# A change to a kernel

A Trainium2 kernel in raw Bass. Each change is traced through the code before it is run; then its result is given, and at the end why.

## The inputs

From the reference program:

~~~python
D_MODEL = 1024
BATCH = 1
SEQ = 256
DEPTH = 2
DEC_BATCH = 8
DEC_SEQ = 4
PAST_LEN = 1024
PAGE_SIZE = 128
N_HEADS = 16
N_KV_HEADS = 4
HEAD_DIM = D_MODEL // N_HEADS
Q_PER_KV = N_HEADS // N_KV_HEADS
IDX_HEADS = 16
IDX_DIM = 64
TOPK_MAX = 256
Q_BLOCK = 128
ATTN_SCALE = HEAD_DIM ** -0.5
INDEX_SCALE = (IDX_HEADS ** -0.5) * (IDX_DIM ** -0.5)
Q_COLS = N_HEADS * HEAD_DIM
KV_COLS = N_KV_HEADS * HEAD_DIM
QI_COLS = IDX_HEADS * IDX_DIM
IN_SPLITS = (Q_COLS, KV_COLS, KV_COLS, QI_COLS, IDX_DIM, IDX_HEADS)
IN_COLS = Q_COLS + 2 * KV_COLS + QI_COLS + IDX_DIM + IDX_HEADS
SSM_GROUP = 16
SSM_GROUPS = D_MODEL // SSM_GROUP
SSM_STATE = 64
DT_MIN = 0.001
DT_MAX = 0.1
D_FF = 2816
N_EXPERTS = 8
TOP_K_EXPERTS = 2
D_FF_EXPERT = 2816
N_ATTN_LAYERS = (DEPTH + 1) // 2
N_SSM_LAYERS = DEPTH // 2
RMS_EPS = 1e-6
kernel_name = "dsa_s5_hybrid_decode_step"
~~~

The reference program's inputs, by name, type and shape:

~~~text
x_prompt: float32 [1, 256, 1024]
x_sample: float32 [8, 4, 1024]
cache_k: float32 [1, 80, 128, 4, 64]
cache_v: float32 [1, 80, 128, 4, 64]
cache_kidx: float32 [1, 80, 128, 64]
state_s5_re: float32 [1, 8, 64, 64]
state_s5_im: float32 [1, 8, 64, 64]
page_table: int32 [8, 8]
attn_norm_g: float32 [1, 1024]
attn_w_in: float32 [1, 1024, 2640]
attn_g_q: float32 [1, 64]
attn_g_k: float32 [1, 64]
attn_g_kidx: float32 [1, 64]
attn_w_o: float32 [1, 1024, 1024]
dense_norm_g: float32 [1, 1024]
dense_w_gate: float32 [1, 1024, 2816]
dense_w_up: float32 [1, 1024, 2816]
dense_w_down: float32 [1, 2816, 1024]
s5_norm_g: float32 [1, 1024]
s5_w_in: float32 [1, 1024, 1024]
s5_a_re: float32 [1, 64, 64]
s5_a_im: float32 [1, 64, 64]
s5_log_dt: float32 [1, 64]
s5_b_re: float32 [1, 64, 64, 16]
s5_b_im: float32 [1, 64, 64, 16]
s5_c_re: float32 [1, 64, 16, 64]
s5_c_im: float32 [1, 64, 16, 64]
s5_d: float32 [1, 1024]
s5_w_glu: float32 [1, 1024, 2048]
moe_norm_g: float32 [1, 1024]
moe_w_router: float32 [1, 1024, 8]
moe_b_router: float32 [1, 8]
moe_w_gate: float32 [1, 8, 1024, 2816]
moe_w_up: float32 [1, 8, 1024, 2816]
moe_w_down: float32 [1, 8, 2816, 1024]
~~~

## The kernel

This version passes the check below. Parts that the changes do not touch are left out, as marked.

~~~python
import math
import numpy as np
import concourse.bass as bass
from concourse import mybir
P = 128
F32, F32R, BF16, I32 = mybir.dt.float32, mybir.dt.float32r, mybir.dt.bfloat16, mybir.dt.int32
ALU, ACT, AX = mybir.AluOpType, mybir.ActivationFunctionType, mybir.AxisListType
D, KD = 1024, 8
TP, NB, TS = 256, 8, 4
NS = NB * TS
T = TP + NS
BLK = [(0, 128), (128, 128), (256, NS)]
NPG, PG = 8, 128
PAST = NPG * PG
NKEY = PAST + NS
POOL = 80
H, G, HD = 16, 4, 64
TOPK_P, TOPK_S = 64, 256
IDX_SCALE = (16 ** -0.5) * (64 ** -0.5)
ATT_SCALE = HD ** -0.5
FF, NF = 2816, 22
NE = 8
SJ = 32
L = 128
EPS = 1e-6
NEG, GONE = -1.0e30, -3.0e38
CAP = 128
ROUNDS = 3
CH, UNIT, RING = 1024, 3072, 6
U_IN, U_WO, U_GU, U_DN, U_S5 = 0, 7, 10, 25, 33
# ... lines 31 to 36 stand in the diff
SLOT_USES = [len(range(s, NF, MSLOTS)) for s in range(MSLOTS)]
Y_BANKS = (0, 1, 2, 3, 4, 7)
def layout(parts):
    at, n = {}, 0
    for name, size in parts:
        at[name] = (n, size)
        n += size
    return at, n
CONST, NCONST = layout([("ident", 128), ("ones", 128), ("pair", 128), ("iota", 128), ("before", 128),
                        ("nc01", 512), ("wsel", 128), ("nmask", 32)])
CONSTB, NCONSTB = layout([("negid", 128), ("rows", 512)])
PARAM, NPARAM = layout([("g0", 8), ("g1", 8), ("g2", 8), ("g3", 8), ("gq", 1), ("dskip", 8), ("gk", 64),
                        ("gki", 64), ("br", 8), ("are", 32), ("aim", 32), ("ldt", 32), ("wr", 64)])
S5P, NS5P = layout([("bre", 512), ("bim", 512), ("s0", 512)])
A_CONST = 0
A_CONSTB = A_CONST + NCONST
A_PARAM = A_CONSTB + NCONSTB // 2
A_X = A_PARAM + NPARAM
A_XN = A_X + KD * T
# ... lines 56 to 62 stand in the diff
B_Q = B_KI + T
B_QB = B_Q + KD * T
B_KT = B_QB + NB * 64
B_KN = B_KT + 2 * T
B_VN = B_KN + 768
B_KIN = B_VN + 768
B_ST = B_KIN + 432
B_KV = B_ST + 128
B_PB = B_KV + 8192
N_PB = 4448
B_SC = B_PB + N_PB
B_SEL = B_SC + NKEY
B_SCP = B_SEL + NKEY // 2
B_SELP = B_SCP + 512
B_END = B_SELP + 256
D_H = A_PH
# ... lines 79 to 85 stand in the diff
S_S5P = S_XS + 2 * SJ * 32
S_END = S_S5P + NS5P
S_U = A_PH
S_AB = S_U + KD * T
S_G = S_AB + 1024
S_GS = S_G + 512
S_PO = S_GS + 512
# ... lines 93 to 95 left out
M_XN = A_PH
M_RT = M_XN + 3 * D
N_RT = 640
M_S = M_RT + N_RT
M_SG = M_S + 3 * CAP
M_ST = M_SG + 3 * CAP
M_SI = M_ST + T
M_H = M_SI + 2 * CAP
# ... lines 104 to 110 stand in the diff
def build(nc, dr):
    up = lambda n: (n + 31) // 32 * 32
    arena_at = up(nc.sbuf_base)
    arena = nc.alloc_sbuf_tensor("arena", [P, A_END], F32)
    ring_at = up(nc.sbuf_base)
# ... lines 116 to 121 stand in the diff
    counts = nc.alloc_sbuf_tensor("counts", [1, 1], I32)
    ps = nc.alloc_psum_tensor("ps", [P, 8, 512], F32)
    def v(off, *dims):
        n = math.prod(dims)
        a = arena[:, off:off + n]
        if len(dims) == 1:
            return a
        names = "abcdef"[:len(dims)]
        return a.rearrange(f"p ({' '.join(names)}) -> p {' '.join(names)}", **dict(zip(names, dims)))
# ... lines 131 to 137 left out
    def const(name):
# ... lines 139 to 146 left out
    ident, ones, pairsum, iota, before = (const(x) for x in ("ident", "ones", "pair", "iota", "before"))
# ... lines 148 to 153 left out
    x, xn, rstd = v(A_X, KD, T), v(A_XN, KD, T), v(A_RS, T)
    qi, qib = v(B_QI, KD, TP), v(B_QIB, NB, 2, 8, TS)
    kit, q, qb = v(B_KI, T), v(B_Q, KD, T), v(B_QB, NB, 2, 2, G, TS)
    kt = v(B_KT, 2, T)
    kn, vn, kin = v(B_KN, 3, 256), v(B_VN, 3, 256), v(B_KIN, 3, 144)
    st = v(B_ST, 128)
    kidx = v(B_KV, NB, PAST)
# ... lines 161 to 165 left out
    sc = v(B_SC, NKEY)
    sel = vb(B_SEL, NKEY)
    scp = v(B_SCP, 2, TP)
    selp = vb(B_SELP, 2, TP)
    hT, sg = v(D_H, NF, T), v(D_SG, 2, T)
    cs = v(D_CS, 2, SJ, L)
    ct = v(S_CT, 3, SJ, 32)
    bt = v(S_BT, 2, KD, 128)
    xs = v(S_XS, 2, SJ, NS)
# ... lines 175 to 179 left out
    xnat = v(M_XN, 3, D)
# ... lines 181 to 185 left out
    xg_hi, xg_lo, ht_hi, ht_lo = (part(x, k) for x, k in (("xg_hi", KD), ("xg_lo", KD), ("ht_hi", 2), ("ht_lo", 2)))
    wg_hi, wd_hi = part("wg_hi", 2), part("wd_hi", 2)
# ... lines 188 to 191 left out
    def sp_(i, n=1):
        return v(A_SP + SJ * i, n * SJ)
    (DT, LR, LI, MAG, KK, RED, SINT, COST, ABR, ABI, DEN, FR, FI, T1, T2, T3, T4, T5) = range(18)
    PWR, CARRY, LASTG, FIN, EPSC = 18, 20, 22, 24, 26
    def ringc(n, part):
        return ring[:, n % RING, part * CH:(part + 1) * CH].rearrange("p (k m) -> p k m", k=KD)
    def past_keys(b):
        if b // 2 in (0, 3):
            return v(B_KV + (b % 2) * 4096, 2, PAST)
        return ring[:, KV_SLOTS[b // 2][2 * (b % 2)], 0:2 * PAST].rearrange("p (a k) -> p a k", a=2)
    def past_values(b, j):
        if b // 2 in (0, 3):
            return v(B_KV + (b % 2) * 4096 + 2048 + j * 256, 256)
        slots = KV_SLOTS[b // 2]
# ... lines 206 to 220 stand in the diff
    def moe_slot_lo(s):
        return ring_lo[:, s, :] if s < RING else more_lo[:, s - RING, :]
    block = nc.Block()
    block.__enter__()
    def page(eng, b, j):
        i = b * NPG + j
        return eng.value_load(pages[0:1, i:i + 1], min_val=0, max_val=POOL - 1)
    def kv_place_free(eng, bp):
        if bp == 0:
            eng.wait_ge(S["idx"], 4)
        elif bp == 1:
# ... lines 232 to 244 stand in the diff
            sp.dma_start(ring[:, n % RING, :], dr["wpre"][n]).then_inc(S[f"ld{n % RING}"], 16)
        for n in range(U_WO):
            load_unit(n)
        for b in range(NB):
            if b % 2 == 0:
                kv_place_free(sp, b // 2)
            for j in range(NPG):
                r = page(sp, b, j)
                sp.dma_start(past_keys(b)[:, :, j * PG:(j + 1) * PG],
                             dr["ck"][bass.ds(r, 1)].rearrange("a p c k -> p (a c) k")
                             ).then_inc(S[f"k_in{b // 2}"], 16)
        sp.wait_ge(S["so_mm"], 3)
        for n in range(U_WO, U_WO + 6):
            load_unit(n)
        sp.wait_ge(S["so_mm"], 4)
        sp.dma_start(v(S_S5P, NS5P), dr["s5p"]).then_inc(S["s5p"], 16)
        for n in range(U_WO + 6, U_PRE):
            if n == U_S5 + 1:
                sp.wait_ge(S["tab"], 1)
                sp.dma_start(v(S_CT, 2, SJ, 32), dr["s5c"]).then_inc(S["s5c"], 16)
# ... lines 265 to 290 left out
        for i, (t0, nt) in enumerate(BLK):
            sp.wait_ge(S["fin_c"], 2 * (i + 1))
            sp.dma_start(dr["y"][t0:t0 + nt, :], v(M_XN, 3, D)[0:nt, i, :]).then_inc(S["out"], 16)
        sp.wait_ge(S["out"], 16 * 3)
        sp.wait_ge(S["act"], 16 * ACT_STORES)
    @block.tensor
    def _(pe):
        mm = nc.tensor.matmul
        def unit_in(n):
            pe.wait_ge(S[f"ld{n % RING}"], 16 * (n // RING + 1))
        def norm_sums(i):
            pe.wait_ge(S["sq"], i + 1)
            for k in range(KD):
                m = mm(ps[:, 7, 0:T], ones, xn[:, k, :], start=(k == 0), stop=(k == KD - 1))
            m.then_inc(S["ss"], 1)
        def project(out, chunk, i=None):
            for k in range(KD):
                if i is not None:
# ... lines 309 to 315 stand in the diff
                unit_in(c // 3)
            if c >= 4:
                pe.wait_ge(S["qi_ev"], c - 3)
            m = project(ps[:, c % 4, 0:T], ringc(c // 3, c % 3), 0 if c == 0 else None)
            m.then_inc(S["qi_mm"], 1)
            if c % 3 == 2:
                pe.wait_ge(S["qi_mm"], c + 1)
                pe.sem_inc(S["unit"], 1)
        for i, (t0, nt) in enumerate(BLK):
# ... lines 325 to 327 left out
            m.then_inc(S["ki_mm"], 1)
        pe.wait_ge(S["ki_mm"], 3)
        pe.sem_inc(S["unit"], 1)
        def q_chunk(c):
            n, part = U_IN + (CQ + c) // 3, (CQ + c) % 3
            unit_in(n)
            if c < 4:
                pe.wait_ge(S["qi_ev"], 4 + c + 1)
# ... lines 336 to 340 left out
                pe.sem_inc(S["unit"], 1)
# ... lines 342 to 345 left out
            nc.tensor.transpose(ps[:, 4, t0:t0 + nt], kin[0:nt, i, 0:128], ident[0:nt, 0:nt]).then_inc(S["ki_tr"], 1)
# ... lines 347 to 367 left out
        for part, (c0, nn) in enumerate(((0, 512), (512, 512), (1024, NS))):
# ... lines 369 to 386 left out
        pe.sem_inc(S["unit"], 2)
        for hf in range(2):
# ... lines 389 to 478 left out
        def s_values(bp):
            pe.wait_ge(S["sl_n"], bp + 1)
            pr = prob[bp % 2]
            for gi, blocks in enumerate(((0, 1, 2, 3), (4, 5, 6, 7), (8,))):
# ... lines 483 to 491 left out
                m.then_inc(S["st_mm"], 1)
            pe.wait_ge(S["st_c"], 3 * bp + 3)
            pe.wait_ge(S[f"v_in{bp}"], 16 * 2 * NPG)
            pt = probt[bp % 2]
            for b2 in range(2):
                for p in range(2):
                    col = 64 * b2 + 32 * p
                    o = ps[:, 3 * (bp % 2) + 2, 128 + col:128 + col + 32]
                    for j in range(9):
                        nk = 128 if j < 8 else NS
                        w = past_values(2 * bp + b2, j)[:, p * 128:(p + 1) * 128] if j < 8 else vn[0:NS, 2, p * 128:(p + 1) * 128]
                        m = mm(o, w, pt[0:nk, j, col:col + 32], start=(j == 0), stop=(j == 8))
            m.then_inc(S["so_mm"], 1)
        for bp in (0, 2):
            s_logits(bp)
            s_logits(bp + 1)
            s_values(bp)
            s_values(bp + 1)
        pe.wait_ge(S["so"], 4)
# ... lines 511 to 520 stand in the diff
        norm_sums(1)
        for f in range(NF):
# ... lines 523 to 532 stand in the diff
                    pe.sem_inc(S["unit"], 1)
        for mch in range(8):
            n = U_DN + mch
            unit_in(n)
            if mch >= 2:
                pe.wait_ge(S["dn"], mch - 1)
            w = ring[:, n % RING, 0:NF * 128].rearrange("p (k m) -> p k m", k=NF)
            for f in range(NF):
                if mch == 0:
                    pe.wait_ge(S["h"], f + 1)
                m = mm(ps[:, 6 + mch % 2, 0:T], w[:, f, :], hT[:, f, :], start=(f == 0), stop=(f == NF - 1))
            m.then_inc(S["dn_mm"], 1)
            pe.wait_ge(S["dn_mm"], mch + 1)
            pe.sem_inc(S["unit"], 1)
# ... lines 547 to 556 stand in the diff
                pe.sem_inc(S["unit"], 1)
        pe.wait_ge(S["bd"], 1)
        for part in range(2):
            if part:
                pe.wait_ge(S["bd"], 2)
            for mch in range(8):
                m = nc.tensor.transpose(ps[:, 2 * part + mch // 4, (mch % 4) * 128:(mch % 4) * 128 + 128],
                                        nbd[:, 4 * mch:4 * mch + 4].rearrange("p a b c -> p (a b c)"), ident)
            m.then_inc(S["bt_mm"], 1)
        pe.wait_ge(S["u"], 8)
        pe.wait_ge(S["bt"], 2)
        pe.wait_ge(S["ctn"], 1)
        def s_in(i):
# ... lines 570 to 572 left out
            if i >= 4:
                pe.wait_ge(S["pin"], i - 3)
            if i >= SJ + 4:
                pe.wait_ge(S["xs"], i - SJ - 3)
# ... lines 577 to 580 left out
        def s_out(i):
# ... lines 582 to 591 left out
            mm(o, ct[:, 1, j, :], pb[:, 0, :], start=False, stop=True).then_inc(S["y_mm"], 1)
# ... lines 593 to 597 left out
        pe.wait_ge(S["hs"], 1)
        for mch in range(8):
            for qd in range(4):
                j = 4 * mch + qd
                o = ps[32 * qd:32 * qd + 32, 6, mch * NS:(mch + 1) * NS]
                mm(o, ct[:, 0, j, :], xs[:, 0, j, :], start=True, stop=False)
                m = mm(o, ct[:, 1, j, :], xs[:, 1, j, :], start=False, stop=True)
        m.then_inc(S["ys_mm"], 1)
        pe.wait_ge(S["z"], 16)
        pe.wait_ge(S["zs"], 1)
        for mch in range(8):
            if mch >= 2:
                pe.wait_ge(S["glu"], mch - 1)
# ... lines 611 to 618 stand in the diff
        norm_sums(3)
        pe.wait_ge(S["xn"], 32)
        for i, (t0, nt) in enumerate(BLK):
            for k in range(KD):
                m = mm(ps[0:nt, 6, i * 8:i * 8 + 8], xn[:, k, t0:t0 + nt], wr[:, k, :], start=(k == 0), stop=(k == KD - 1))
        m.then_inc(S["rl_mm"], 1)
        for i, (t0, nt) in enumerate(BLK):
            for hf in range(2):
                b = 2 * i + hf
                if b == 0:
                    pe.wait_ge(S["glu"], 8)
                for k in range(4):
                    m = nc.tensor.transpose(ps[0:nt, b, k * 128:(k + 1) * 128], xn[:, 4 * hf + k, t0:t0 + nt], ident)
                m.then_inc(S["xt_mm"], 1)
        pe.wait_ge(S["route"], 1)
# ... lines 634 to 640 left out
        m.then_inc(S["pos_mm"], 1)
        def gather(n):
            pe.wait_ge(S["mS"], n + 1)
            for k in range(KD):
# ... lines 645 to 647 left out
                if k % 4 == 3:
                    m.then_inc(S["mg_mm"], 1)
        def expert(n):
            pe.wait_ge(S["xg_lo"], n * 2 + 2)
            def gate_up(j):
                if j == 2:
                    pe.wait_ge(S["macc"], n * 8 + 5)
                if j > 2:
                    pe.wait_ge(S["mh"], n * NF + (j - 2))
# ... lines 657 to 663 stand in the diff
                    mm(o, xg_hi[:, k, :], lo[:, c], start=False, stop=False)
                    m = mm(o, xg_lo[:, k, :], wg_hi[:, j % 2, c], start=False, stop=(k == KD - 1))
                m.then_inc(S["mgu"], 1)
            def turn(j):
                pe.wait_ge(S["mh"], n * NF + (j + 1))
                if j >= 2:
                    pe.wait_ge(S["ht_lo"], n * NF + (j - 1))
                nc.tensor.transpose(ps[:, 5 + j % 2, 0:CAP], he[:, j % 2, :], ident).then_inc(S["ht_mm"], 1)
            def down(j):
                pe.wait_ge(S["ht_lo"], n * NF + (j + 1))
                pe.wait_ge(S["wd_lo"], n * NF + (j + 1))
                if j == 0:
                    pe.wait_ge(S["macc"], n * 8 + 7)
                lo = moe_slot_lo(j % MSLOTS)[:, 2 * CH:3 * CH]
# ... lines 678 to 683 left out
                m.then_inc(S["unit"], 1)
# ... lines 685 to 707 left out
        pe.wait_ge(S["cnt"], 1)
# ... lines 709 to 712 left out
        pe.wait_ge(S["moe_end"], 1)
        for i, (t0, nt) in enumerate(BLK):
            for hf in range(2):
# ... lines 716 to 718 left out
                m.then_inc(S["fin_mm"], 1)
    @block.scalar
    def _(act):
        a = nc.scalar.activation
        cp = nc.scalar.copy
        eps = sp_(EPSC)[:, 0:1]
        def norm(i):
            a(xn.rearrange("p a b -> p (a b)"), x.rearrange("p a b -> p (a b)"), ACT.Square).then_inc(S["sq"], 1)
            act.wait_ge(S["ss"], i + 1)
# ... lines 728 to 735 stand in the diff
        act.wait_ge(S["s5a"], 1)
        a(sp_(MAG), sp_(LR), ACT.Exp).then_inc(S["s5b"], 1)
        act.wait_ge(S["s5a"], 2)
        a(sp_(SINT), sp_(RED), ACT.Sin)
        a(sp_(COST), sp_(T1), ACT.Sin).then_inc(S["s5b"], 1)
        act.wait_ge(S["z_bd"], 1)
        for c in range(8):
            act.wait_ge(S["qi_mm"], c + 1)
            b = ps[:, c % 4, :]
            cp(qi[:, c, :], b[:, 0:TP])
# ... lines 746 to 748 left out
            m.then_inc(S["qi_ev"], 1)
        for i, (t0, nt) in enumerate(BLK):
            act.wait_ge(S["ki_mm"], i + 1)
            if i:
                act.wait_ge(S["ki_ev"], i)
            cp(kin[0:nt, i, 0:64], ps[0:nt, 4 + i, 0:64])
            a(kin[0:nt, i, 128:144], ps[0:nt, 4 + i, 64:80], ACT.Copy, scale=IDX_SCALE)
            a(st[0:nt, 16:80], ps[0:nt, 4 + i, 0:64], ACT.Square, accum_out=st[0:nt, i:i + 1]).then_inc(S["ki_ev"], 1)
# ... lines 757 to 779 left out
        for hf in range(2):
# ... lines 781 to 808 left out
        def p_exp(i):
# ... lines 810 to 817 left out
            for g in range(G):
                m = a(v(B_PB + (i % 2) * 1024, G, 256)[:, g, 0:nk],
                      ps[:, 2 * (i % 2) + g // 2, (g % 2) * 256:(g % 2) * 256 + nk], ACT.Exp,
                      bias=stt[:, 4 + g:5 + g], scale=ATT_SCALE, accum_out=stt[:, 8 + g:9 + g])
# ... lines 822 to 833 left out
        def s_exp(bp):
            act.wait_ge(S["sl_mx"], bp + 1)
            if bp == 0:
                act.wait_ge(S["po_mm"], 8)
            if bp >= 2:
                act.wait_ge(S["st_mm"], 3 * (bp - 1))
            b = ps[:, 3 * (bp % 2):3 * (bp % 2) + 3, :].rearrange("p a b -> p (a b)")
            stt = st[:, 64 + 16 * (bp % 2):80 + 16 * (bp % 2)]
            a(prob[bp % 2], b[:, 0:NKEY], ACT.Exp, bias=stt[:, 1:2], scale=ATT_SCALE, accum_out=stt[:, 2:3]
              ).then_inc(S["sl_e"], 1)
        def s_turn(bp):
            for gi in range(3):
                k = 3 * bp + gi
                act.wait_ge(S["st_mm"], k + 1)
                if gi == 0 and bp >= 2:
                    act.wait_ge(S["so_mm"], bp - 1)
                pt = probt[bp % 2].rearrange("p a b -> p (a b)")
                if gi < 2:
                    cp(pt[:, gi * 512:gi * 512 + 512], ps[:, 6 + k % 2, :]).then_inc(S["st_c"], 1)
                else:
                    cp(pt[0:NS, 1024:1152], ps[0:NS, 6 + k % 2, 0:128]).then_inc(S["st_c"], 1)
        for bp in (0, 2):
            s_exp(bp)
# ... lines 857 to 874 stand in the diff
            cp(bt[:, part].rearrange("p a b -> p (a b)"),
               ps[:, 2 * part:2 * part + 2, :].rearrange("p a b -> p (a b)")).then_inc(S["bt"], 1)
        for i in range(2 * SJ + 8):
            if SJ <= i < 2 * SJ:
                act.wait_ge(S["pin"], i + 1)
                cp(xs[:, :, i - SJ, :], ps[:, i % 4, 0:2 * (L + NS)].rearrange("p (a t) -> p a t", a=2)[:, :, L:L + NS]
                   ).then_inc(S["xs"], 1)
            k = i - 2
            if 0 <= k < 2 * SJ:
                act.wait_ge(S["gs"], k + 1)
                if k == SJ:
                    act.wait_ge(S["carry"], 1)
                gv = v(S_GS + (k % 2) * 256, 2, L)
                cp(v(A_SP + SJ * LASTG, 2, SJ)[:, :, k % SJ], gv[:, :, L - 1]).then_inc(S["last"], 1)
            zi = i // 4 - 2
            if i % 4 == 3 and 0 <= zi < 16:
                act.wait_ge(S["zin"], zi + 1)
                bk, mch = zi // 8, zi % 8
# ... lines 893 to 899 stand in the diff
            a(v(S_G, 2, T)[:, mch % 2, :], ps[:, 2 + mch % 2, 0:T], ACT.Sigmoid).then_inc(S["gsg"], 1)
        act.dma_start(dr["s5p_out"], v(A_SP + SJ * FIN, 2 * SJ)).then_inc(S["act"], 16)
        for part in range(2):
            act.dma_start(dr["s5s_out"][part], v(S_PO, 2, SJ, NB)[:, part]).then_inc(S["act"], 16)
        act.wait_ge(S["glu"], 8)
        norm(3)
        for b in range(6):
            i, hf = b // 2, b % 2
            nt = BLK[i][1]
            act.wait_ge(S["xt_mm"], b + 1)
            m = cp(xnat[0:nt, i, hf * 512:(hf + 1) * 512], ps[0:nt, b, :])
        m.then_inc(S["xnat"], 1)
        act.wait_ge(S["rexp"], 1)
        lg = v(M_RT, 3, 8)
        for i in range(3):
            m = a(v(M_RT + 48, 3, 8)[:, i, :], lg[:, i, :], ACT.Exp, bias=v(M_RT + 72, 3, 8)[:, i, 0:1])
        m.then_inc(S["rexp"], 1)
        def gathered(n):
            for hf in range(2):
                act.wait_ge(S["mg_mm"], n * 2 + (hf + 1))
                cp(xg_hi[:, 4 * hf:4 * hf + 4, :].rearrange("p a b -> p (a b)"), ps[:, 5 + hf, :]
                   ).then_inc(S["xg_hi"], 1)
        def gate_up_high(n, j):
# ... lines 923 to 929 stand in the diff
            for j in range(NF + 1):
                if j < NF:
                    act.wait_ge(S["mgu"], n * NF + (j + 1))
                    if j > 1:
                        act.wait_ge(S["mh"], n * NF + (j - 1))
                    a(sil[:, j % 2, :], ps[:, j % 3, 0:CAP], ACT.Silu).then_inc(S["msil"], 1)
                if j >= 1:
                    act.wait_ge(S["ht_mm"], n * NF + j)
                    if j >= 3:
                        act.wait_ge(S["unit"], n * NF + (U_PRE + j - 2))
                    cp(ht_hi[:, (j - 1) % 2, :], ps[:, 5 + (j - 1) % 2, 0:CAP]).then_inc(S["ht_hi"], 1)
                if j + 2 < NF:
                    gate_up_high(n, j + 2)
                if j < NF:
                    if j >= 2:
                        act.wait_ge(S["unit"], n * NF + (U_PRE + j - 1))
                    cp(wd_hi[:, j % 2, :], moe_slot(j % MSLOTS)[:, 2 * CH:3 * CH]).then_inc(S["wd_hi"], 1)
                if j == 5:
                    act.wait_ge(S["mSt"], n + 1)
                    cp(gatedT, ps[:, 7, 0:T]).then_inc(S["mStc"], 1)
# ... lines 950 to 958 left out
        for b in range(6):
            i, hf = b // 2, b % 2
            nt = BLK[i][1]
            act.wait_ge(S["fin_mm"], b + 1)
            cp(xnat[0:nt, i, hf * 512:(hf + 1) * 512], ps[0:nt, Y_BANKS[b], :]).then_inc(S["fin_c"], 1)
    @block.vector
    def _(dve):
        V = nc.vector
        chained = [0]
        def link(ins):
            chained[0] += 1
            ins.then_inc(S["dve"], 1)
            dve.wait_ge(S["dve"], chained[0])
        V.memset(sp_(EPSC)[:, 0:1], EPS).then_inc(S["bias"], 1)
        link(V.memset(v(B_KN, B_KV - B_KN), 0.0))
        def norm(i):
            dve.wait_ge(S["rt"], i + 1)
            link(V.reciprocal(rstd, rstd))
# ... lines 977 to 983 stand in the diff
        def ts(o, a_, s1, op0, s2=None, op1=None):
            if op1 is None:
                link(V.tensor_scalar(sp_(o), sp_(a_), s1, None, op0))
            else:
                link(V.tensor_scalar(sp_(o), sp_(a_), s1, s2, op0, op1))
        def reduce_angle(o, src):
            big = 1.5 * 2.0 ** 23
            ts(T2, src, 1.0 / (2 * math.pi), ALU.mult, big, ALU.add)
            ts(T2, T2, big, ALU.subtract)
# ... lines 993 to 999 left out
        dve.wait_ge(S["s5b"], 1)
        link(V.tensor_tensor(sp_(LR), param("are"), sp_(DT), ALU.mult))
        V.tensor_tensor(sp_(LI), param("aim"), sp_(DT), ALU.mult).then_inc(S["s5a"], 1)
        dve.wait_ge(S["s5a"], 1)
# ... lines 1004 to 1006 left out
        dve.sem_inc(S["s5a"], 1)
# ... lines 1008 to 1033 left out
        for b2 in range(2):
            for r in range(2):
                dst = st[0:NS, :].rearrange("p (b r c t) -> p b r c t", b=2, r=2, c=8)[:, b2, r]
# ... lines 1037 to 1057 left out
        for hf in range(2):
# ... lines 1059 to 1064 left out
            dve.sem_inc(S["q_n"], 1)
# ... lines 1066 to 1106 left out
            V.tensor_scalar(stt[:, 4:8], stt[:, 0:4], ATT_SCALE, None, ALU.mult).then_inc(S["pl_mx"], 1)
# ... lines 1108 to 1129 left out
        V.tensor_scalar(sel[0:NS, :], sc[0:NS, :], -2.0e38, None, ALU.is_gt).then_inc(S["sel"], 1)
        def s_max(bp):
            stt = st[:, 64 + 16 * (bp % 2):80 + 16 * (bp % 2)]
            b = ps[:, 3 * (bp % 2):3 * (bp % 2) + 3, :].rearrange("p a b -> p (a b)")
            dve.wait_ge(S["sl_mm"], bp + 1)
            link(V.tensor_reduce(stt[:, 0:1], b[:, 0:NKEY], AX.X, ALU.max, negate=True))
            V.tensor_scalar(stt[:, 1:2], stt[:, 0:1], ATT_SCALE, None, ALU.mult).then_inc(S["sl_mx"], 1)
            dve.wait_ge(S["sl_e"], bp + 1)
            link(V.reciprocal(stt[:, 3:4], stt[:, 2:3]))
            V.tensor_scalar(prob[bp % 2], prob[bp % 2], stt[:, 3:4], None, ALU.mult).then_inc(S["sl_n"], 1)
        def s_done(bp):
            dve.wait_ge(S["so_mm"], bp + 1)
            for r in range(2):
                o = slice(64 * r, 64 * r + 64)
                for b2 in range(2):
                    t0 = TP + (2 * bp + b2) * TS
                    src = ps[o, 3 * (bp % 2) + 2, 128 + 64 * b2:192 + 64 * b2].rearrange(
                        "q (p r g t) -> q p r g t", p=2, r=2, g=G)[:, :, r]
                    dst = xn[o, :, t0:t0 + TS].rearrange("q (p g) t -> q p g t", p=2)
                    m = V.tensor_copy(dst, src)
            m.then_inc(S["so"], 1)
        for bp in (0, 2):
            s_max(bp)
# ... lines 1153 to 1187 stand in the diff
        frb = sp_(FR).unsqueeze(2).broadcast_to([P, SJ, 16])
        fib = sp_(FI).unsqueeze(2).broadcast_to([P, SJ, 16])
        for part in range(2):
            V.tensor_tensor(t1, nbim if part else nbre, frb, ALU.mult)
            link(V.tensor_tensor(t2, nbre if part else nbim, fib, ALU.mult))
            if part:
                dve.wait_ge(S["bt_mm"], 1)
            for g2 in range(2):
                o = slice(64 * g2, 64 * g2 + 64)
                link(V.tensor_tensor(nbd[o, :, g2, :], t1[o], t2[o], ALU.add if part else ALU.subtract))
            dve.sem_inc(S["bd"], 1)
        dve.wait_ge(S["s5c"], 16)
        link(V.tensor_scalar(ct[:, 2], ct[:, 0], -1.0, None, ALU.mult))
        V.tensor_scalar(ct[:, 1], ct[:, 1], -1.0, None, ALU.mult).then_inc(S["ctn"], 1)
        link(V.memset(v(A_SP + SJ * CARRY, 2 * SJ), 0.0))
        carry = v(A_SP + SJ * CARRY, 2, SJ)
# ... lines 1204 to 1221 left out
        def sum_in(i):
            ab, gin = v(S_AB + (i % 2) * 512, 2, 2, L), v(S_G + (i % 2) * 256, 2, L)
# ... lines 1224 to 1227 left out
            V.tensor_tensor(gin[:, 1], ab[:, 0, 1], ab[:, 1, 0], ALU.subtract).then_inc(S["gin"], 1)
        def scan(i):
            j = i % SJ
            gin, gs = v(S_G + (i % 2) * 256, 2, L), v(S_GS + (i % 2) * 256, 2, L)
# ... lines 1232 to 1237 left out
            V.tensor_tensor_scan(gs[:, 1], mg, gin[:, 1], carry[:, 1, j:j + 1], ALU.mult, ALU.add).then_inc(S["gs"], 1)
# ... lines 1239 to 1266 left out
        dve.wait_ge(S["gs"], 2 * SJ)
        for t in range(TS):
            hr, hi = (s0[:, 0], s0[:, 1]) if t == 0 else (xv[:, 0, :, :, t - 1], xv[:, 1, :, :, t - 1])
            for part in range(2):
                V.tensor_tensor(ta, hi if part else hr, abr, ALU.mult)
                link(V.tensor_tensor(tb, hr if part else hi, abi, ALU.mult))
                link(V.tensor_tensor(ta, ta, tb, ALU.add if part else ALU.subtract))
                link(V.tensor_tensor(xv[:, part, :, :, t], xv[:, part, :, :, t], ta, ALU.add))
        dve.sem_inc(S["hs"], 1)
        for zi in range(14, 16):
            z_in(zi)
        dve.wait_ge(S["y_mm"], 64)
        dve.wait_ge(S["po_out"], 64)
        link(V.tensor_copy(v(S_PO, 2, SJ, NB), xv[:, :, :, :, TS - 1]))
        dve.wait_ge(S["ys_mm"], 1)
        dve.wait_ge(S["z"], 16)
# ... lines 1283 to 1289 stand in the diff
            V.tensor_tensor(x[:, mch, :], x[:, mch, :], sgm, ALU.add).then_inc(S["glu"], 1)
        norm(3)
        R = lambda k: v(M_RT + 24 * k, 3, 8)
        lg, selm, ex, mx, gt, eq, comb, pos = (R(k) for k in range(8))
        link(V.memset(v(M_RT, N_RT), 0.0))
        dve.wait_ge(S["rl_mm"], 1)
        for i, (t0, nt) in enumerate(BLK):
            link(V.tensor_tensor(lg[0:nt, i, :], ps[0:nt, 6, i * 8:i * 8 + 8], param("br")[0:nt, :], ALU.add))
# ... lines 1298 to 1308 left out
        V.tensor_tensor(selm, gt, eq, ALU.add).then_inc(S["route"], 1)
        dve.wait_ge(S["route"], 1)
        link(V.tensor_scalar(mx, mx, -1.0, None, ALU.mult))
        dve.sem_inc(S["rexp"], 1)
# ... lines 1313 to 1326 left out
        V.tensor_copy(counts[0:1, 0:1], v(M_RT + 216, 1)[0:1, :]).then_inc(S["cnt"], 1)
        dve.wait_ge(S["cnt"], 1)
        dve.wait_ge(S["act"], 16 * ACT_STORES)
        dve.wait_ge(S["xnat"], 1)
        posr, selr, comr = (v(M_RT + o, 80) for o in (240, 320, 400))
        def select(n):
# ... lines 1333 to 1337 left out
                                    comr[0:nt, bass.ds(c, 1)], ALU.is_equal, ALU.mult)
            m.then_inc(S["mS"], 1)
        def gathered(n):
            for hf in range(2):
                dve.wait_ge(S["xg_hi"], n * 2 + (hf + 1))
                k = slice(4 * hf, 4 * hf + 4)
                V.tensor_tensor(xg_lo[:, k, :], ps[:, 5 + hf, :].rearrange("p (a b) -> p a b", a=4), xg_hi[:, k, :],
# ... lines 1345 to 1354 stand in the diff
            for j in range(NF + 1):
                if j < NF:
                    dve.wait_ge(S["msil"], n * NF + (j + 1))
                    if j >= 2:
                        dve.wait_ge(S["ht_mm"], n * NF + (j - 1))
                    V.tensor_tensor(he[:, j % 2, :], sil[:, j % 2, :], ps[:, j % 3, CAP:2 * CAP], ALU.mult
                                    ).then_inc(S["mh"], 1)
                if j >= 1:
                    dve.wait_ge(S["ht_hi"], n * NF + j)
                    if j >= 3:
                        dve.wait_ge(S["unit"], n * NF + (U_PRE + j - 2))
                    V.tensor_tensor(ht_lo[:, (j - 1) % 2, :], ps[:, 5 + (j - 1) % 2, 0:CAP], ht_hi[:, (j - 1) % 2, :],
                                    ALU.subtract).then_inc(S["ht_lo"], 1)
                if j + 2 < NF:
                    gate_up_low(n, j + 2)
                if j == 6:
                    dve.wait_ge(S["mSt"], n + 1)
                    select(n + 1)
            dve.wait_ge(S["unit"], n * NF + (U_PRE + NF))
            V.tensor_copy(yn, ps[:, 3:5, :].rearrange("p a b -> p (a b)")
                          ).then_inc(S["my"], 1)
            gathered(n + 1)
            for k in range(KD):
                dve.wait_ge(S["msc_mm"], n * KD + (k + 1))
                V.tensor_tensor(x[:, k, :], x[:, k, :], ps[:, SCATTER_BANKS[k % 4], 0:T], ALU.add
                                ).then_inc(S["macc"], 1)
        dve.sem_inc(S["macc"], KD)
# ... lines 1382 to 1385 left out
        more = dve.value_load(counts[0:1, 0:1], min_val=0, max_val=T)
        with dve.If(more > CAP):
            with dve.Fori(NE, ROUNDS * NE) as n:
                expert(n)
        V.memset(v(M_RT, 1), 0.0).then_inc(S["moe_end"], 1)
    @block.gpsimd
    def _(pool):
# ... lines 1393 to 1399 stand in the diff
                pool.dma_start(kidx[:, b, j * PG:(j + 1) * PG],
                               dr["cki"][bass.ds(r, 1)].rearrange("a p k -> p (a k)")).then_inc(S["kidx"], 16)
        for b in range(NB):
            if b % 2 == 0:
                kv_place_free(pool, b // 2)
            for j in range(NPG):
# ... lines 1406 to 1411 stand in the diff
            if i >= 2:
                pool.wait_ge(S["y_mm"], i - 1)
            gs = v(S_GS + (i % 2) * 256, 2, L)
            g.tensor_tensor(v(S_PO + (i % 2) * 512, 2, 2, L), gs.unsqueeze(1).broadcast_to([P, 2, 2, L]),
                            cs[:, :, j].unsqueeze(2).broadcast_to([P, 2, 2, L]), ALU.mult).then_inc(S["po_out"], 1)
        def expert(n):
            for j in range(NF):
                pool.wait_ge(S["wd_hi"], n * NF + (j + 1))
                c = slice(2 * CH, 3 * CH)
                g.tensor_tensor(moe_slot_lo(j % MSLOTS)[:, c], moe_slot(j % MSLOTS)[:, c], wd_hi[:, j % 2, :],
                                ALU.subtract).then_inc(S["wd_lo"], 1)
        with pool.Fori(0, NE) as n:
            expert(n)
        pool.wait_ge(S["cnt"], 1)
# ... lines 1426 to 1454 left out
def lay_out(i):
# ... lines 1456 to 1472 left out
    wo = f["attn_w_o"][0][np.concatenate(order)]
# ... lines 1474 to 1480 left out
    for k in range(8):
        dn = wd[:, 128 * k:128 * k + 128].reshape(NF, P, 128).transpose(1, 0, 2).reshape(P, NF * 128)
# ... lines 1483 to 1491 left out
    for src, part in ((mg, 0), (mu, 1)):
# ... lines 1493 to 1522 left out
    sc = np.zeros((2, 2, 64, SJ, 2, 16), np.float32)
# ... lines 1524 to 1531 left out
def kernel(**inputs):
# ... lines 1533 to 1536 left out
    dr = {k: nc.dram_tensor(k, a.shape, mybir.dt.from_np(a.dtype), kind="ExternalInput").ap() for k, a in arrays.items()}
    for k, shape in OUTS.items():
        dr[k] = nc.dram_tensor(k, shape, F32, kind="ExternalOutput").ap()
# ... lines 1540 to 1544 left out
    sp = r["s5p_out"].reshape(2, 64, 2, SJ).transpose(2, 3, 0, 1).reshape(2, 1, 1, 64, 64)
    ss = r["s5s_out"].reshape(2, 2, 64, SJ, NB).transpose(0, 4, 3, 1, 2).reshape(2, 1, NB, 64, 64)
# ... lines 1547 to 1551 left out
~~~

## The check

Each version is built for the chip and then run in the instruction-level simulator with its race detector on. The run must end, and the outputs must be finite and agree with the reference within bounds. A version can fail by a data race, a semaphore race, a deadlock, NaN or inf, wrong values, a read of memory that it has not written, or a refusal by the build. The simulator fills memory that was never written with NaN and refuses most reads of bytes that still belong to an earlier tile.

## Change 1, to the kernel above

~~~diff
--- before.py
+++ after.py
@@ -31,6 +31,7 @@
 U_PRE = 41
 MSLOTS = 8
 KV_SLOTS = {1: (4, 5, 0), 2: (1, 2, 3)}
+C_GU, C_U, C_GL, C_END = 8, 52, 60, 76
 CQI, CKI, CQ, CK, CV = 0, 8, 9, 17, 19
 ACT_STORES = 12
 SCATTER_BANKS = (2, 3, 4, 7)
@@ -56,7 +57,7 @@
 A_RS = A_XN + KD * T
 A_SP = A_RS + T
 N_SP = 40 * SJ
-A_PH = A_SP + N_SP
+A_PH = (A_SP + N_SP + 7) // 8 * 8
 B_QI = A_PH
 B_QIB = B_QI + KD * TP
 B_KI = B_QIB + NB * 64
@@ -79,7 +80,8 @@
 D_SG = D_H + NF * T
 D_CS = D_SG + 2 * T
 D_TMP = D_CS + 2 * SJ * L
-D_END = D_TMP + SJ * L
+D_XH = D_TMP + SJ * L
+D_END = D_XH + KD * T
 S_CT = D_CS + 2 * SJ * L
 S_BT = S_CT + 3 * SJ * 32
 S_XS = S_BT + 2 * KD * 128
@@ -104,7 +106,7 @@
 M_YN = M_H + 2 * CAP
 SPLIT, NSPLIT = layout([("xg_hi", KD * CAP), ("xg_lo", KD * CAP), ("ht_hi", 2 * CAP), ("ht_lo", 2 * CAP),
                         ("wg_hi", 4 * CH), ("wd_hi", 2 * CH)])
-M_SPLIT = M_YN + D
+M_SPLIT = (M_YN + D + 7) // 8 * 8
 M_RING = M_SPLIT + NSPLIT
 M_END = M_RING + (MSLOTS - RING) * UNIT
 A_END = max(B_END, D_END, S_END, M_END)
@@ -116,6 +118,10 @@
     ring = nc.alloc_sbuf_tensor("ring", [P, RING, UNIT], F32)
     split = nc.alloc_sbuf_tensor_at("split", [P, NSPLIT], F32R, offset=arena_at + 4 * M_SPLIT, align_bytes=4)
     ring_lo = nc.alloc_sbuf_tensor_at("ring_lo", [P, RING, UNIT], F32R, offset=ring_at)
+    chunk_hi = nc.alloc_sbuf_tensor("chunk_hi", [P, 2, CH], F32R)
+    xn_lo_at = nc.alloc_sbuf_tensor_at("xn_lo", [P, KD, T], F32R, offset=arena_at + 4 * A_XN, align_bytes=4)
+    xn_hi_at = nc.alloc_sbuf_tensor_at("xn_hi", [P, KD, T], F32R, offset=arena_at + 4 * D_XH, align_bytes=4)
+    z_hi_at = nc.alloc_sbuf_tensor_at("z_hi", [P, KD, T], F32R, offset=arena_at + 4 * S_U, align_bytes=4)
     more_lo = nc.alloc_sbuf_tensor_at("more_lo", [P, MSLOTS - RING, UNIT], F32R, offset=arena_at + 4 * M_RING,
                                       align_bytes=4)
     pages = nc.alloc_sbuf_tensor("pages", [1, NB * NPG], I32)
@@ -206,15 +212,15 @@
         if b % 2 == 0:
             return ring[:, slots[1], j * 256:(j + 1) * 256]
         return ring[:, slots[j // 4], 2048 + (j % 4) * 256:2304 + (j % 4) * 256]
-    names = """const xin pages ld0 ld1 ld2 ld3 ld4 ld5 moe_in0 moe_in1 moe_in2 moe_in3 moe_in4 moe_in5 moe_in6 moe_in7
-        moe_in8 moe_in9 moe_in10 unit sq ss rt xn bias qi_mm qi_ev z_bd ki_mm ki_ev ki_rt kin ki_tr ki_tc
-        kidx idx relu wrep wr_mm wsel sc_mm sc sel q_mm q_ev q_sq q_ss q_rt q_st q_n qb kv_mm kv_ev kv_rt
-        kv_v kn kt_mm kt pi_mm pi_relu pi_acc selp pl_mm pl_mx pl_e pl_n pt_mm pt_c po_mm po k_in0 k_in1
-        k_in2 k_in3 v_in0 v_in1 v_in2 v_in3 sl_mm sl_mx sl_e sl_n st_mm st_c so_mm so wo_mm wo gu_mm gsil h
-        dn_mm dn s5p s5c s5a s5b tab u_mm u bd bt_mm bt ctn xg_hi xg_lo wg_hi wg_lo wd_hi wd_lo ht_mm ht_hi
-        ht_lo bu_mm pin gin gs po_out y_mm zin z last carry xs hs ys_mm zs_in zs gl_mm gsg glu xt_mm xnat
-        rl_mm route pos_mm rexp cnt mS mSt mStc mg_mm mgu msil mh my msc_mm macc moe_end fin_mm fin_c out
-        dve act""".split()
+    names = """const ld0 ld1 ld2 ld3 ld4 ld5 moe_in0 moe_in1 moe_in2 moe_in3 moe_in4 moe_in5 moe_in6 moe_in7 moe_in8
+        moe_in9 moe_in10 unit sq ss rt xn bias qi_mm qi_ev z_bd ki_mm ki_ev ki_rt kin ki_tr ki_tc kidx idx
+        relu wrep wr_mm wsel sc_mm sc sel q_mm q_ev q_sq q_ss q_rt q_st q_n qb kv_mm kv_ev kv_rt kv_v kn
+        kt_mm kt pi_mm pi_relu pi_acc selp pl_mm pl_mx pl_e pl_n pt_mm pt_c po_mm po k_in0 k_in1 k_in2 k_in3
+        v_in0 v_in1 v_in2 v_in3 sl_mm sl_mx sl_e sl_n st_mm st_c so_mm so wo_mm wo gu_mm gsil h dn_mm dn s5p
+        s5c s5a s5b tab u_mm u bd bt_mm bt ctn chunk_hi chunk_lo xn_hi xn_lo rot xg_hi xg_lo wd_hi wd_lo
+        ht_mm ht_hi ht_lo bu_mm pin gin gs po_out y_mm zin z last carry xs hs ys_mm zs_in zs gl_mm gsg glu
+        xt_mm xnat rl_mm route pos_mm rexp cnt mS mSt mStc mg_mm mgu msil mh my msc_mm macc moe_end fin_mm
+        fin_c out dve act""".split()
     S = {n: nc.alloc_semaphore(n) for n in names}
     def moe_slot(s):
         return ring[:, s, :] if s < RING else v(M_RING + (s - RING) * UNIT, UNIT)
@@ -232,13 +238,21 @@
             eng.wait_ge(S["unit"], 7)
         elif bp == 3:
             eng.wait_ge(S["so_mm"], 1)
+    def split_chunk(c):
+        if c < C_GU:
+            return U_WO + c // 3, c % 3, "wo_mm", c + 1
+        if c < C_U:
+            return U_GU + (c - C_GU) // 3, (c - C_GU) % 3, "gu_mm", c - C_GU + 1
+        if c < C_GL:
+            return U_S5 + (c - C_U) // 3, (c - C_U) % 3, "u_mm", c - C_U + 1
+        return U_S5 + (8 + c - C_GL) // 3, (8 + c - C_GL) % 3, "gl_mm", c - C_GL + 1
     @block.sync
     def _(sp):
         sp.dma_start(arena[:, A_PARAM:A_PARAM + NPARAM], dr["params"]).then_inc(S["const"], 16)
         sp.dma_start(arena[:, A_CONST:A_CONST + NCONST], dr["consts"]).then_inc(S["const"], 16)
         sp.dma_start(arena[:, A_CONSTB:A_CONSTB + NCONSTB // 2], dr["constsb"]).then_inc(S["const"], 16)
-        sp.dma_start(arena[:, A_X:A_X + KD * T], dr["xt"]).then_inc(S["xin"], 16)
-        sp.dma_start(pages[0:1, :], dr["page_table"]).then_inc(S["pages"], 16)
+        sp.dma_start(arena[:, A_X:A_X + KD * T], dr["xt"]).then_inc(S["const"], 16)
+        sp.dma_start(pages[0:1, :], dr["page_table"]).then_inc(S["const"], 16)
         def load_unit(n):
             if n >= RING:
                 sp.wait_ge(S["unit"], n - RING + 1)
@@ -309,7 +323,19 @@
                     pe.wait_ge(S["xn"], KD * i + k + 1)
                 m = mm(out, chunk[:, k, :], xn[:, k, :], start=(k == 0), stop=(k == KD - 1))
             return m
-        pe.wait_ge(S["const"], 48)
+        def project_split(out, c, run=None, hi=xn_hi_at):
+            n, part, _, _ = split_chunk(c)
+            pe.wait_ge(S["chunk_lo"], c + 1)
+            lo = ring_lo[:, n % RING, part * CH:(part + 1) * CH]
+            for k in range(KD):
+                if run is not None:
+                    pe.wait_ge(S["xn_lo"], KD * run + k + 1)
+                w = slice(k * 128, (k + 1) * 128)
+                mm(out, chunk_hi[:, c % 2, w], hi[:, k, :], start=(k == 0), stop=False)
+                mm(out, lo[:, w], hi[:, k, :], start=False, stop=False)
+                m = mm(out, chunk_hi[:, c % 2, w], xn_lo_at[:, k, :], start=False, stop=(k == KD - 1))
+            return m
+        pe.wait_ge(S["const"], 80)
         norm_sums(0)
         for c in range(8):
             if c % 3 == 0:
@@ -511,10 +537,9 @@
         pe.wait_ge(S["po"], 8)
         for mch in range(8):
             n, part = U_WO + mch // 3, mch % 3
-            unit_in(n)
             if mch >= 4:
                 pe.wait_ge(S["wo"], mch - 3)
-            project(ps[:, mch % 4, 0:T], ringc(n, part)).then_inc(S["wo_mm"], 1)
+            project_split(ps[:, mch % 4, 0:T], mch, 0 if mch == 0 else None).then_inc(S["wo_mm"], 1)
             if part == 2 or mch == 7:
                 pe.wait_ge(S["wo_mm"], mch + 1)
                 pe.sem_inc(S["unit"], 1)
@@ -523,10 +548,9 @@
             for w in range(2):
                 c = 2 * f + w
                 n, part = U_GU + c // 3, c % 3
-                unit_in(n)
                 if f >= 3:
                     pe.wait_ge(S["h"], f - 2)
-                m = project(ps[:, 3 * w + f % 3, 0:T], ringc(n, part), 1 if c == 0 else None)
+                m = project_split(ps[:, 3 * w + f % 3, 0:T], C_GU + c, 1 if c == 0 else None)
                 m.then_inc(S["gu_mm"], 1)
                 if part == 2 or c == 2 * NF - 1:
                     pe.wait_ge(S["gu_mm"], c + 1)
@@ -547,10 +571,9 @@
         norm_sums(2)
         for mch in range(8):
             n, part = U_S5 + mch // 3, mch % 3
-            unit_in(n)
             if mch >= 2:
                 pe.wait_ge(S["u"], mch - 1)
-            m = project(ps[:, 4 + mch % 2, 0:T], ringc(n, part), 2 if mch == 0 else None)
+            m = project_split(ps[:, 4 + mch % 2, 0:T], C_U + mch, 2 if mch == 0 else None)
             m.then_inc(S["u_mm"], 1)
             if part == 2:
                 pe.wait_ge(S["u_mm"], mch + 1)
@@ -611,8 +634,8 @@
             for w in range(2):
                 c = 8 + 2 * mch + w
                 n, part = U_S5 + c // 3, c % 3
-                unit_in(n)
-                project(ps[:, 2 * w + mch % 2, 0:T], ringc(n, part)).then_inc(S["gl_mm"], 1)
+                project_split(ps[:, 2 * w + mch % 2, 0:T], C_GL + 2 * mch + w, 3 if mch + w == 0 else None, z_hi_at
+                              ).then_inc(S["gl_mm"], 1)
                 if part == 2:
                     pe.wait_ge(S["gl_mm"], 2 * mch + w + 1)
                     pe.sem_inc(S["unit"], 1)
@@ -657,7 +680,7 @@
                 lo = moe_slot_lo(j % MSLOTS)[:, 0:2 * CH]
                 for k in range(KD):
                     if k % 4 == 0:
-                        pe.wait_ge(S["wg_lo"], n * (2 * NF) + (2 * j + k // 4 + 1))
+                        pe.wait_ge(S["chunk_lo"], n * (2 * NF) + (C_END + 2 * j + k // 4 + 1))
                     c = slice(k * 256, (k + 1) * 256)
                     o = ps[:, j % 3, 0:256]
                     mm(o, xg_hi[:, k, :], wg_hi[:, j % 2, c], start=(k == 0), stop=False)
@@ -728,8 +751,17 @@
             if i:
                 act.wait_ge(S["xn"], KD * i)
             a(rstd, ps[:, 7, 0:T], ACT.Sqrt, bias=eps, scale=1.0 / D).then_inc(S["rt"], 1)
-        act.wait_ge(S["xin"], 16)
-        act.wait_ge(S["const"], 48)
+        def chunk_high(c):
+            n, part, _, _ = split_chunk(c)
+            act.wait_ge(S[f"ld{n % RING}"], 16 * (n // RING + 1))
+            if c >= 2:
+                _, _, sem, count = split_chunk(c - 2)
+                act.wait_ge(S[sem], count)
+            cp(chunk_hi[:, c % 2, :], ring[:, n % RING, part * CH:(part + 1) * CH]).then_inc(S["chunk_hi"], 1)
+        def input_high(dst):
+            for k in range(KD):
+                cp(dst[:, k, :], xn[:, k, :]).then_inc(S["xn_hi"], 1)
+                act.wait_ge(S["const"], 80)
         act.wait_ge(S["bias"], 1)
         norm(0)
         a(sp_(DT), param("ldt"), ACT.Exp).then_inc(S["s5b"], 1)
@@ -857,18 +889,35 @@
             s_exp(bp + 1)
             s_turn(bp)
             s_turn(bp + 1)
+        chunk_high(0)
+        chunk_high(1)
+        act.wait_ge(S["so"], 4)
+        act.wait_ge(S["po"], 8)
+        input_high(xn_hi_at)
+        for c in range(2, C_GU + 2):
+            chunk_high(c)
         act.wait_ge(S["wo"], 8)
         act.wait_ge(S["act"], 16 * 9)
         norm(1)
+        act.wait_ge(S["xn"], KD * 2)
+        input_high(xn_hi_at)
         for f in range(NF):
+            for w in range(2):
+                if C_GU + 2 * f + w + 2 < C_U:
+                    chunk_high(C_GU + 2 * f + w + 2)
             act.wait_ge(S["gu_mm"], 2 * f + 1)
             if f >= 2:
                 act.wait_ge(S["h"], f - 1)
             a(sg[:, f % 2, :], ps[:, f % 3, 0:T], ACT.Silu).then_inc(S["gsil"], 1)
+        chunk_high(C_U)
+        chunk_high(C_U + 1)
         act.wait_ge(S["dn"], 8)
         norm(2)
+        act.wait_ge(S["xn"], KD * 3)
+        input_high(xn_hi_at)
         for mch in range(8):
             act.wait_ge(S["u_mm"], mch + 1)
+            chunk_high(C_U + mch + 2)
             cp(u[:, mch, :], ps[:, 4 + mch % 2, 0:T]).then_inc(S["u"], 1)
         for part in range(2):
             act.wait_ge(S["bt_mm"], part + 1)
@@ -893,7 +942,13 @@
                 a(xn[:, mch, bk * L:(bk + 1) * L], v(S_Z, 2, L)[:, zi % 2, :], ACT.Gelu_apprx_tanh).then_inc(S["z"], 1)
         act.wait_ge(S["zs_in"], 1)
         a(xn[:, :, TP:T], v(S_Z, KD, NS), ACT.Gelu_apprx_tanh).then_inc(S["zs"], 1)
+        act.wait_ge(S["z"], 16)
+        act.wait_ge(S["zs"], 1)
+        input_high(z_hi_at)
         for mch in range(8):
+            for c in (C_GL + 2 * mch + 2, C_GL + 2 * mch + 3):
+                if c < C_END:
+                    chunk_high(c)
             act.wait_ge(S["gl_mm"], 2 * mch + 2)
             if mch >= 2:
                 act.wait_ge(S["glu"], mch - 1)
@@ -923,7 +978,7 @@
             act.wait_ge(S[f"moe_in{j % MSLOTS}"], n * (16 * SLOT_USES[j % MSLOTS]) + 16 * (j // MSLOTS + 1))
             for hf in range(2):
                 c = slice(hf * CH, (hf + 1) * CH)
-                cp(wg_hi[:, j % 2, c], moe_slot(j % MSLOTS)[:, c]).then_inc(S["wg_hi"], 1)
+                cp(wg_hi[:, j % 2, c], moe_slot(j % MSLOTS)[:, c]).then_inc(S["chunk_hi"], 1)
         def expert(n):
             gate_up_high(n, 0)
             gate_up_high(n, 1)
@@ -977,7 +1032,17 @@
             for k in range(KD):
                 V.scalar_tensor_tensor(out=xn[:, k, :], in0=x[:, k, :], scalar=gains[i][:, k:k + 1], in1=rstd,
                                        op0=ALU.mult, op1=ALU.mult).then_inc(S["xn"], 1)
-        dve.wait_ge(S["const"], 48)
+        def chunk_low(c):
+            n, part, _, _ = split_chunk(c)
+            w = slice(part * CH, (part + 1) * CH)
+            dve.wait_ge(S["chunk_hi"], c + 1)
+            V.tensor_tensor(ring_lo[:, n % RING, w], ring[:, n % RING, w], chunk_hi[:, c % 2, :], ALU.subtract
+                            ).then_inc(S["chunk_lo"], 1)
+        def input_low(run, hi):
+            for k in range(KD):
+                dve.wait_ge(S["xn_hi"], KD * run + k + 1)
+                V.tensor_tensor(xn_lo_at[:, k, :], xn[:, k, :], hi[:, k, :], ALU.subtract).then_inc(S["xn_lo"], 1)
+        dve.wait_ge(S["const"], 80)
         norm(0)
         def tt(o, a_, b_, op):
             link(V.tensor_tensor(sp_(o), sp_(a_), sp_(b_), op))
@@ -1153,35 +1218,35 @@
             s_max(bp + 1)
             s_done(bp)
             s_done(bp + 1)
+        chunk_low(0)
+        chunk_low(1)
+        input_low(0, xn_hi_at)
         for mch in range(8):
             dve.wait_ge(S["wo_mm"], mch + 1)
+            chunk_low(mch + 2)
             V.tensor_tensor(x[:, mch, :], x[:, mch, :], ps[:, mch % 4, 0:T], ALU.add).then_inc(S["wo"], 1)
         dve.wait_ge(S["act"], 16 * 9)
         norm(1)
+        input_low(1, xn_hi_at)
         def h_chunk(f):
             dve.wait_ge(S["gsil"], f + 1)
             dve.wait_ge(S["gu_mm"], 2 * f + 2)
             V.tensor_tensor(hT[:, f, :], sg[:, f % 2, :], ps[:, 3 + f % 3, 0:T], ALU.mult).then_inc(S["h"], 1)
-        def rotations(w, part):
-            c0, s0_ = cs[:, 0], cs[:, 1]
-            if w == 0:
-                link(V.tensor_copy(cs[:, part, :, 0], sp_(SINT if part else COST)))
-                return
-            t1, t2 = (v(D_TMP + i * SJ * L // 2, SJ * w).rearrange("p (a b) -> p a b", a=SJ) for i in range(2))
-            cw = c0[:, :, w - 1:w].broadcast_to([P, SJ, w])
-            sw = s0_[:, :, w - 1:w].broadcast_to([P, SJ, w])
-            V.tensor_tensor(t1, s0_[:, :, 0:w] if part else c0[:, :, 0:w], cw, ALU.mult)
-            link(V.tensor_tensor(t2, c0[:, :, 0:w] if part else s0_[:, :, 0:w], sw, ALU.mult))
-            link(V.tensor_tensor(cs[:, part, :, w:2 * w], t1, t2, ALU.add if part else ALU.subtract))
         for f in range(NF):
+            for w in range(2):
+                if C_GU + 2 * f + w + 2 < C_U:
+                    chunk_low(C_GU + 2 * f + w + 2)
             h_chunk(f)
-            if 2 <= f < 18:
-                rotations((1 << ((f - 2) // 2)) // 2, f % 2)
-        dve.sem_inc(S["tab"], 1)
         for mch in range(8):
             dve.wait_ge(S["dn_mm"], mch + 1)
             V.tensor_tensor(x[:, mch, :], x[:, mch, :], ps[:, 6 + mch % 2, 0:T], ALU.add).then_inc(S["dn"], 1)
+            if mch == 6:
+                chunk_low(C_U)
+                chunk_low(C_U + 1)
         norm(2)
+        input_low(2, xn_hi_at)
+        for c in range(C_U + 2, C_GL + 2):
+            chunk_low(c)
         dve.wait_ge(S["s5p"], 16)
         link(V.memset(v(S_NB, 1024), 0.0))
         t1, t2 = v(S_AB, SJ, 16), v(S_G, SJ, 16)
@@ -1283,7 +1348,11 @@
         zs = v(S_Z, KD, NS)
         link(V.tensor_tensor(zs, u[:, :, TP:T], param("dskip").unsqueeze(2).broadcast_to([P, KD, NS]), ALU.mult))
         V.tensor_tensor(zs, zs, ps[:, 6, 0:KD * NS].rearrange("p (a b) -> p a b", a=KD), ALU.add).then_inc(S["zs_in"], 1)
+        input_low(3, z_hi_at)
         for mch in range(8):
+            for c in (C_GL + 2 * mch + 2, C_GL + 2 * mch + 3):
+                if c < C_END:
+                    chunk_low(c)
             sgm = v(S_G, 2, T)[:, mch % 2, :]
             dve.wait_ge(S["gsg"], mch + 1)
             link(V.tensor_tensor(sgm, sgm, ps[:, mch % 2, 0:T], ALU.mult))
@@ -1345,10 +1414,10 @@
                                 ALU.subtract).then_inc(S["xg_lo"], 1)
         def gate_up_low(n, j):
             for hf in range(2):
-                dve.wait_ge(S["wg_hi"], n * (2 * NF) + (2 * j + hf + 1))
+                dve.wait_ge(S["chunk_hi"], n * (2 * NF) + (C_END + 2 * j + hf + 1))
                 c = slice(hf * CH, (hf + 1) * CH)
                 V.tensor_tensor(moe_slot_lo(j % MSLOTS)[:, c], moe_slot(j % MSLOTS)[:, c], wg_hi[:, j % 2, c],
-                                ALU.subtract).then_inc(S["wg_lo"], 1)
+                                ALU.subtract).then_inc(S["chunk_lo"], 1)
         def expert(n):
             gate_up_low(n, 0)
             gate_up_low(n, 1)
@@ -1393,7 +1462,7 @@
         g = nc.gpsimd
         g.memset(v(B_QIB, NB * 64), 0.0)
         g.memset(v(B_QB, NB * 64), 0.0).then_inc(S["z_bd"], 1)
-        pool.wait_ge(S["pages"], 16)
+        pool.wait_ge(S["const"], 80)
         for b in range(NB):
             for j in range(NPG):
                 r = page(pool, b, j)
@@ -1406,6 +1475,28 @@
                 r = page(pool, b, j)
                 pool.dma_start(past_values(b, j), dr["cv"][bass.ds(r, 1)].rearrange("a p c -> p (a c)")
                                ).then_inc(S[f"v_in{b // 2}"], 16)
+        turned = [0]
+        def turn_link(ins):
+            turned[0] += 1
+            ins.then_inc(S["rot"], 1)
+            pool.wait_ge(S["rot"], turned[0])
+        def rotations(w, part):
+            c0, s0_ = cs[:, 0], cs[:, 1]
+            if w == 0:
+                turn_link(g.tensor_copy(cs[:, part, :, 0], sp_(SINT if part else COST)))
+                return
+            t1, t2 = (v(D_TMP + i * SJ * L // 2, SJ * w).rearrange("p (a b) -> p a b", a=SJ) for i in range(2))
+            cw = c0[:, :, w - 1:w].broadcast_to([P, SJ, w])
+            sw = s0_[:, :, w - 1:w].broadcast_to([P, SJ, w])
+            g.tensor_tensor(t1, s0_[:, :, 0:w] if part else c0[:, :, 0:w], cw, ALU.mult)
+            turn_link(g.tensor_tensor(t2, c0[:, :, 0:w] if part else s0_[:, :, 0:w], sw, ALU.mult))
+            turn_link(g.tensor_tensor(cs[:, part, :, w:2 * w], t1, t2, ALU.add if part else ALU.subtract))
+        pool.wait_ge(S["s5b"], 3)
+        pool.wait_ge(S["wo"], 1)
+        for w in (0, 1, 2, 4, 8, 16, 32, 64):
+            for part in range(2):
+                rotations(w, part)
+        pool.sem_inc(S["tab"], 1)
         for i in range(2 * SJ):
             j = i % SJ
             pool.wait_ge(S["gs"], i + 1)
~~~

### Trace

1. The diff, in order.
   - Constants: C_GU=8, C_U=52, C_GL=60, C_END=76.
   - A_PH and M_SPLIT are rounded up to 8. D_XH (KD*T) is added after D_TMP.
   - New F32R tensors: chunk_hi [P,2,CH], plus xn_lo over xn, xn_hi at D_XH and z_hi at S_U.
   - Semaphores: xin, pages, wg_hi and wg_lo go; chunk_hi, chunk_lo, xn_hi, xn_lo and rot come.
   - split_chunk is added. The xt and page-table loads now increment const.
   - PE: waits const 80; project_split replaces project for wo, gate/up, S5 in and GLU; expert waits on chunk_lo.
   - ACT: chunk_high and input_high are added, the xin and const waits at the head are removed, and calls are placed in each phase.
   - DVE: chunk_low and input_low are added, const 80, and rotations are removed.
   - Pool: const 80 replaces pages; rotations are added and end with tab.

2. Shared const semaphore. Five loads each add 16, so the total is 80. DVE, PE and Pool wait for the full 80, which is met only when all five have landed. The Trainium skill's DMA page warns that partial counts on a shared semaphore prove nothing, and 80 is not partial. This closes for those three engines.

3. Chunk double buffer. `chunk_high(c)` waits the matmul semaphore of chunk c-2.
   - c=2 waits wo_mm 1; c=8 waits wo_mm 7; c=9 waits wo_mm 8; c=10 waits gu_mm 1; c=52 waits gu_mm 43; c=60 waits u_mm 7; c=75 waits gl_mm 14.
   - The DVE read of chunk_hi precedes that matmul through `pe.wait_ge(S["chunk_lo"], c + 1)`.
   - `ring_lo` covers the ring's own bytes. DVE subtracts in place after chunk_hi, and PE reads ring_lo only after chunk_lo. The unit increments still follow the matmul counts. No slot is refilled early.

4. Does the chain deadlock?
   - wo: PE mch 0 needs chunk_lo 1, and DVE issues chunks 0 and 1 before its loop. At mch 0, DVE needs chunk_hi 3, and ACT gives it after wo_mm 1. The last trip makes chunk 9.
   - Gate/up: f=0 uses chunks 8 and 9, already made; 10 and 11 follow gu_mm 1 and 2. The guard `< C_U` stops at 51.
   - C_U=52 reads unit 33, which needs unit 28, reached after dn_mm 3. DVE makes chunks 52 and 53 at mch 6, after that. Unit 34 waits tab, which Pool gives independently.
   - u loop: ACT chunk 54 after u_mm 1, the last is 61. GLU: chunks 62 and 63 after gl_mm 1 and 2, the last is 75.
   - No cycle appears.

5. Expert counts: 76 chunk increments precede the MoE, so `C_END + 2 * j + hf + 1` starts at 77. PE uses the same base. Consistent.

6. Is xn overwritten too early? input_low waits `KD * run + k + 1` on xn_hi, so ACT has read chunk k first. For runs 1 and 2, ACT waits xn at 16 and 24; for run 0 it waits so 4 and po 8; for run 3 it waits z 16 and zs 1. PE waits xn_lo. norm(1) squares into xn only after wo 8, so all wo matmuls are done. Closed.

7. Does D_XH collide? Relative to A_PH it spans 19200 to 21504.
   - It overlaps B_PB (16528 to 20976) and the head of B_SC. B_PB's last printed readers, PE's value matmuls, and B_SC's, DVE's `V.tensor_scalar` into sel, precede so 4.
   - It also overlaps S_BT (18176 to 20224) and S_XS; bt is written after the u loop, when every u_mm is counted.
   - z_hi over u: `zs_in` follows DVE's last printed u read, and ACT waits zs before it.
   - Closed as far as the printed lines reach.

8. Rotations on Pool: s5b reaches 3 at the Sin pair. `pool.wait_ge(S["wo"], 1)` puts the cs region past so_mm 4. All operands are in SBUF, and `turn_link` waits the rot semaphore between dependent instructions. The first of each product pair has no increment of its own; its partner's completion on the same in-order engine and same partitions covers it. DVE reaches cs after s5c, which SP issues after tab. Closed.

9. ACT's head. The removed lines were `act.wait_ge(S["xin"], 16)` and `act.wait_ge(S["const"], 48)`. Where does the replacement sit? In the new text `act.wait_ge(S["const"], 80)` is indented under `for k in range(KD):` inside `input_high`, after the copy. It is a body line of that function, which first runs after the attention phase. At the head, ACT's stream is therefore `act.wait_ge(S["bias"], 1)` and then `norm(0)`.

10. Does bias imply the load? DVE issues `V.memset(sp_(EPSC)[:, 0:1], EPS).then_inc(S["bias"], 1)` as its first instruction, ahead of its own const wait. So bias reaches 1 with no DMA ordered before it. `norm(0)` then starts with `a(xn..., x..., ACT.Square)`, which reads all of x, KD*T = 2304 floats at A_X. The only printed writer before it is `sp.dma_start(arena[:, A_X:A_X + KD * T], dr["xt"])`, the fourth load on SP. The Trainium skill's DMA page puts a DMA's fixed cost at about 2 µs and says the full increment is what shows that data has landed. ACT observes no such increment.

11. Does a later wait cover the Square? `act.wait_ge(S["ss"], i + 1)` follows it, and PE's norm_sums itself waits sq, which the Square increments. So PE's const 80 comes too late to order the Square; it covers only the later reads, such as `param("ldt")`. Nothing orders the DMA write of x against ACT's read. On any plausible timing the read also comes first and meets bytes filled with NaN.

12. Weighing. Buffers, counts and phases of the split close. The displaced const wait leaves ACT's first Square reading x beside its own load on every schedule. With the race detector on, the unordered SBUF read and DMA write should be met first; NaN or a never-written read are the rival names for the same fault. The forecast is a data race.

Verdict before the run: it fails with a data race (chance of passing: 3 in 100).

### Result

The version read memory that it had not written, or went out of bounds.

~~~text
RuntimeError: Attempt to read data for sbuf tensor arena (id: 6) accessed memory that's uninitialized
~~~

## Why change 1 failed

Another version passed the same check. Against the failing version:

~~~diff
--- before.py
+++ after.py
@@ -761,7 +761,7 @@
         def input_high(dst):
             for k in range(KD):
                 cp(dst[:, k, :], xn[:, k, :]).then_inc(S["xn_hi"], 1)
-                act.wait_ge(S["const"], 80)
+        act.wait_ge(S["const"], 80)
         act.wait_ge(S["bias"], 1)
         norm(0)
         a(sp_(DT), param("ldt"), ACT.Exp).then_inc(S["s5b"], 1)
@@ -1493,6 +1493,7 @@
             turn_link(g.tensor_tensor(cs[:, part, :, w:2 * w], t1, t2, ALU.add if part else ALU.subtract))
         pool.wait_ge(S["s5b"], 3)
         pool.wait_ge(S["wo"], 1)
+        pool.wait_ge(S["act"], 16 * 9)
         for w in (0, 1, 2, 4, 8, 16, 32, 64):
             for part in range(2):
                 rotations(w, part)
~~~

The cause is the misplaced const wait on the scalar engine. The diff removes `act.wait_ge(S["xin"], 16)` and `act.wait_ge(S["const"], 48)`. Their successor `act.wait_ge(S["const"], 80)` is indented inside the k loop of `input_high`, so nothing at the head runs it. There ACT waits only `act.wait_ge(S["bias"], 1)`, which DVE raises from its first memset with no DMA before it. `norm(0)` then squares x, KD*T = 2304 floats of arena. Their only printed writer before it is the fourth load on SP. The read came before that load had landed, and the simulator refused it as uninitialized. The message names arena but not the instruction; the Square is the first printed ACT read that lost its wait.

The first hunk moves the wait out of the function, ahead of `norm(0)`. Since 80 is five full increments of 16, this cures the fault. The deciding rule, that landed data is shown only by the full semaphore count, comes from the Trainium skill's DMA page. On a chip nothing would hold ACT back either, so it could square stale bytes.

The second hunk is a separate cure: Pool's rotations had lost the wait for the nine ACT stores. Any failure from that is not run.

The trace in hindsight. Steps 9 to 11 found the cause. Step 12 went wrong in choosing "The forecast is a data race". It assumed the race detector speaks first, though step 11 had already said that the read comes first and meets unwritten bytes. ACT's only hold is one memset, while x comes only with the fourth load on SP. The check also lists a read of unwritten memory as a failure of its own.

Step 8 closed too early. It said `pool.wait_ge(S["wo"], 1)` frees the cs region. On DVE the rotations stood behind `dve.wait_ge(S["act"], 16 * 9)`; the move to Pool dropped that wait. From A_PH, cs covers 6912 to 15104, while kn, vn and kin cover 6240 to 8208. The stores' sources are not printed, so an overwrite of bytes still being stored is likely, not shown. The printed wait alone exposed the loss. The passing version restores it with `pool.wait_ge(S["act"], 16 * 9)`.

To carry over. When a change merges load semaphores or moves a block to another engine, check that each engine still executes its full-count waits before its first dependent access, reading the indentation. If the unguarded access is an ACT or DVE read of SBUF, like the Square here, that comes before anything has written its bytes, forecast an uninitialized read ahead of a race.
